# A change to a kernel

A Trainium2 kernel in raw Bass. Each change is traced through the code before it is run; then its result is given, and at the end why.

## The inputs

From the reference program:

~~~python
D_MODEL = 1024
BATCH = 1
SEQ = 256
DEPTH = 2
HEAD_DIM = 64
D_MIX = D_MODEL
RWKV_HEADS = (3 * D_MIX) // (8 * HEAD_DIM)
D_RWKV = RWKV_HEADS * HEAD_DIM
ATTN_HEADS = (3 * D_MIX) // (8 * HEAD_DIM)
D_ATTN = ATTN_HEADS * HEAD_DIM
D_CONV = D_MIX - D_RWKV - D_ATTN
DECAY_LORA = 32
ICLR_LORA = 32
GATE_LORA = 64
CONV_WIDTH = 31
DILATED_PATTERNS = ((128, 1), (512, 4), (2048, 16))
ATTN_BLOCK = 128
D_FF = 2816
NORM_EPS = 1e-6
RWKV_GN_EPS = 64e-5
CONV_LN_EPS = 1e-5
D_SHIFT = 3 * D_RWKV + DECAY_LORA + ICLR_LORA + GATE_LORA
D_IN = D_SHIFT + 3 * D_ATTN + 2 * D_CONV
DEPTH_2 = 1
D_MIX_2 = D_MODEL
ATTN_WIDTH = D_MIX_2 // 2
CONV_WIDTH_2 = D_MIX_2 // 4
POOL_WIDTH = D_MIX_2 - ATTN_WIDTH - CONV_WIDTH_2
N_ATTN_HEADS = ATTN_WIDTH // HEAD_DIM
POOL_WINDOWS = (2, 4, 8, 16)
N_POOL_GROUPS = len(POOL_WINDOWS)
POOL_GROUP = POOL_WIDTH // N_POOL_GROUPS
CONV_K = 3
MOBA_BLOCK = 256
MOBA_TOP_K = 3
NUM_BUCKETS = 32
MAX_DISTANCE = 1024
LN_EPS = 1e-5
NEG_INF = -1e30
def setup_inputs(seed=0):
    out = dict(first_inputs(seed))
    for name, value in second_inputs(seed + 1).items():
        if name != "x":
            out[name + "_2"] = value
    return out
def setup_inputs(seed=0):
    import zlib
    import numpy as np
    out = dict(_drawn_inputs(seed))
    spreads = {}
    factors = {'rwkv_w2': 4.036,
     'rwkv_k_k': 3.358,
     'rwkv_ln_b': 7.518,
     'attn_q_norm': 5.203,
     'attn_k_norm': 5.025,
     'conv_dw_b': 3.351,
     'conv_ln_b': 7.426,
     'ln1_g_2': 2.835}
    for name, (base, spread) in spreads.items():
        noise = np.random.default_rng([zlib.crc32(name.encode()), seed]).standard_normal(out[name].shape)
        drawn = base * np.exp(spread * noise) if base else spread * noise
        out[name] = __import__('jax').numpy.asarray(drawn.astype(out[name].dtype))
    for name, factor in factors.items():
        out[name] = (out[name] * factor).astype(out[name].dtype)
    return out
~~~

## The kernel

This version passes the check below. Parts that the changes do not touch are left out, as marked.

~~~python
from contextlib import ExitStack
import numpy as np
import concourse.bass as bass
from concourse import mybir
F32 = mybir.dt.float32
F32R = mybir.dt.float32r
ALU = mybir.AluOpType
ACT = mybir.ActivationFunctionType
AX = mybir.AxisListType.X
P = 128
SEQ, D, DEPTH = 256, 1024, 2
NT = SEQ // P
KC = D // P
# ... lines 14 to 19 left out
NH1, NH2 = 6, 8
# ... lines 21 to 31 left out
TILE2_SLOTS = ["up1", "down1", "gate0", "up0", "down0", "gate1", "up1", "down1", "gate0", "up0"]
OUT2_SLOTS = ["down0", "gate1", "up1", "down1"]
OUT2_PAIRS = (0, 2, 1, 3)
KINDS = ["gate", "up", "down"]
assert GROUPS == 11 and NCH == 23 and DEPTH == 2
R, K, V, LORA, AQ, AK, AV, CU, CG = 0, 3, 6, 9, 10, 13, 16, 19, 21
# ... lines 38 to 42 left out
    rows, at = {}, 0
# ... lines 44 to 50 left out
ROWS, NROWS = param_rows()
B_TAP2, B_BIAS, B_CONV, B_POOL, B_ROWS = 0, 44, 88, 94, 96
def constants():
# ... lines 54 to 61 left out
    parts = {
# ... lines 63 to 84 left out
    at, cols = 0, {}
# ... lines 86 to 94 left out
    hot = np.zeros((33, 384), np.float32)
    hot[bucket, np.arange(384)] = (d >= 0)
    hot[32] = np.where(d < 0, NEG, 0.0)
    heads = f(np.arange(12 * 64)[None, :] // 64 == np.arange(12)[:, None])
    return packed, cols, hot, heads
def chain_plan():
# ... lines 101 to 111 left out
    last = {}
# ... lines 113 to 143 left out
def build(nc, a, out):
    packed_cols = constants()[1]
    ctx = ExitStack()
    with ctx:
        def sb(name, shape):
            return ctx.enter_context(nc.sbuf_tensor(name, shape, F32))
# ... lines 150 to 152 left out
        used = {n: ctx.enter_context(nc.semaphore(f"used_{n}")) for n in KINDS}
# ... lines 154 to 161 left out
        tab_ones = ctx.enter_context(nc.semaphore("tab_ones"))
        tab_psum = ctx.enter_context(nc.semaphore("tab_psum"))
        tab_turned = ctx.enter_context(nc.semaphore("tab_turned"))
        biasrow_mm = ctx.enter_context(nc.semaphore("biasrow_mm"))
# ... lines 166 to 184 left out
        S = {n: ctx.enter_context(nc.semaphore(n)) for n in names}
        past = dict.fromkeys(names, 0)
# ... lines 187 to 195 left out
        row_now = sb("row_now", [P, P])
        par = sb("par", [P, P])
        lora_w = sb("lora_w", [P, 384])
        small = sb("small", [P, 96])
        hot = sb("hot", [33, 384])
# ... lines 201 to 203 left out
        hpair = ctx.enter_context(nc.sbuf_tensor("hT", [P, 2, KC, SEQ], F32R))
        hT = [hpair[:, i] for i in range(2)]
# ... lines 206 to 208 left out
        staged = {n: [over_work(f"{n}_{part}", 4096 * i + 2048 * j, 2048) for j, part in enumerate(("hi", "lo"))]
                  for i, n in enumerate(KINDS)}
        ffT = [over_work(f"ff_{part}", 12288 + 1024 * j, 2, 512) for j, part in enumerate(("hi", "lo"))]
        psum = [ctx.enter_context(nc.psum_tensor(f"bank{i}", [P, 512], F32)) for i in range(8)]
# ... lines 213 to 222 left out
        def const(name, parts=slice(0, P)):
            lo, hi = packed_cols[name]
            return cst[parts, lo:hi]
        ident, pairs, ones = const("ident"), const("pair"), const("ones")
# ... lines 227 to 240 left out
        gate, o = area(o, 3, SEQ)
# ... lines 242 to 251 left out
        SCALED_LAGS = (1, 2, 3, 4, 5)
        parts = [proj[:, K + 1:K + 3, 1:], proj[:, V:V + 2, 1:]]
# ... lines 254 to 288 left out
        tab, o = area(o, 64)
# ... lines 290 to 349 left out
        def last_kind(l, f):
            return "up" if (l, f) == (0, 1) else "gate"
        def ffn_fills(kind):
            return {"gate": GROUPS, "up": GROUPS, "down": GROUPS - 1, kind: GROUPS + 1}
# ... lines 354 to 361 left out
        def act_high(act, uses, sl, more=0, more_kind=0, kind=None, cols=2048):
            kind = kind or sl[:-1]
            act.wait_ge(loaded[sl], uses.now(sl, more) * 16)
            act.wait_ge(used[kind], uses.now(kind, more_kind))
            act.activation(staged[kind][0][:, 0:cols], slot[sl][:, 0:cols], ACT.Copy).then_inc(high[sl], 1)
        def dve_low(dve, uses, sl, more=0, kind=None, cols=2048):
            kind = kind or sl[:-1]
            dve.wait_ge(high[sl], uses.now(sl, more))
            dve.tensor_tensor(staged[kind][1][:, 0:cols], slot[sl][:, 0:cols], staged[kind][0][:, 0:cols].bitcast(F32),
                              ALU.subtract).then_inc(split[sl], 1)
        def tile_ready(pe, uses, sl, more=0):
            pe.wait_ge(split[sl], uses.now(sl, more) + 1)
        def products_done(eng, uses, kind, more=0):
            eng.wait_ge(used[kind], uses.now(kind, more) + 1)
        PASSES = ((0, 0), (0, 1), (1, 0))
        def product(pe, out_, lhs, rhs, first, last, **kw):
            for i, (l_, r_) in enumerate(PASSES):
                mm = pe.matmul(out_, lhs(l_), rhs(r_), start=first and i == 0, stop=last and i == 2, **kw)
            return mm
        def fill(sp, uses, name, src, more=0):
# ... lines 382 to 391 left out
        def sp_ffn(sp, uses, l, wg, g0, wu, u0, wd, last="gate"):
            def gu(g, par_, more=0):
                fill(sp, uses, f"gate{par_}", columns(wg, l, g * 256 + g0), more)
# ... lines 395 to 408 left out
            uses.ffn(last)
        def slots2_before(n):
            return TILE2_SLOTS[:n].count(TILE2_SLOTS[n])
        def kinds2_before(n):
            return [sl[:-1] for sl in TILE2_SLOTS[:n]].count(TILE2_SLOTS[n][:-1])
        def sp_tile2(sp, uses, n, w):
            fill(sp, uses, TILE2_SLOTS[n], columns(w, 0, STARTS2[n] * P), slots2_before(n))
# ... lines 416 to 431 left out
        def later(g):
            return not isinstance(g, int) or g >= 2
        def first_group(g, b):
            return isinstance(g, int) and g + b + past["summed"] == 0
        def opening(g):
            return isinstance(g, int) and g == 0
        def final(g):
            return isinstance(g, int) and g == GROUPS - 1
        def pe_ffn(pe, uses, f, n_norm, last="gate", gained=True, halves=True):
            b = f * GROUPS
            def wide(g, par_, more=0):
# ... lines 443 to 459 stand in the diff
                            mm.then_inc(S["gu_mm"], 1)
                    mm.then_inc(used[name], 1)
            def gu(g, par_, more=0):
                if halves:
                    return wide(g, par_, more)
                if later(g):
                    pe.wait_ge(S["ff_ready"], g + (b - 1) + past["ff_ready"])
# ... lines 467 to 478 stand in the diff
                tile_ready(pe, uses, f"down{par_}", more)
                kind = last if final_ else "down"
                w = [t_[:, :].rearrange("p (c n) -> p c n", n=D) for t_ in staged[kind]]
                def part(j, t, h):
                    at = slice(j * SEQ + t * P, j * SEQ + (t + 1) * P)
                    return product(pe, psum[4 + 2 * t + h][:, :], lambda p_: ffT[p_][:, par_, at],
                                   lambda p_: w[p_][:, j, h * 512:(h + 1) * 512], first and j == 0,
                                   final_ and j == 1, skip_group_check=True)
                if final_:
                    for t, h in HALVES:
                        part(0, t, h)
                        mm = part(1, t, h)
                        if (t, h) != HALVES[-1]:
                            mm.then_inc(S["half_done"], 1)
                else:
                    for j in range(2):
                        for t, h in HALVES:
                            mm = part(j, t, h)
                mm.then_inc(used[kind], 1)
# ... lines 498 to 508 left out
            uses.ffn(last)
        def act_ahead(act, uses, slots=("gate0", "up0")):
            for sl in slots:
                act_high(act, uses, sl)
        def dve_ahead(dve, uses, slots=("gate0", "up0")):
            for sl in slots:
                dve_low(dve, uses, sl)
        def act_ffn(act, uses, f, last):
            b = f * GROUPS
            def low_half(g, q, j):
                if j == 0:
                    act.wait_ge(S["gu_mm"], g * 2 + (2 * b + q + 1) + past["gu_mm"])
                else:
                    products_done(act, uses, ("gate", "up")[q], g)
                if not first_group(g, b):
                    act.wait_ge(S["summed"], g * 4 + (4 * b + 2 * q + j - 3) + past["summed"])
                act.activation(low[:, q, j * SEQ:(j + 1) * SEQ], psum[2 * q + j][:, SEQ:], ACT.Copy)\
                   .then_inc(S["low_copied"], 1)
            def group(g, par_, more):
                low_half(g, 0, 0)
                low_half(g, 0, 1)
                if not final(g):
                    act_high(act, uses, f"gate{1 - par_}", more + par_, g + 1)
                low_half(g, 1, 0)
                low_half(g, 1, 1)
                if opening(g):
                    act_high(act, uses, f"up{1 - par_}", more + par_, g + 1)
                act.wait_ge(S["summed"], g * 4 + (4 * b + 2) + past["summed"])
# ... lines 537 to 539 left out
                if not final(g):
                    if not opening(g):
                        act_high(act, uses, f"up{1 - par_}", more + par_, g + 1)
                    act_high(act, uses, f"down{par_}", more, g)
                else:
                    act_high(act, uses, f"down{par_}", more, g + 1, last)
                if uses.layer + f == 0 and isinstance(g, int) and g == 1:
                    act_bias_row(act)
                if uses.layer + f == 1 and isinstance(g, int) and g < 2:
                    act_bias_out(act, 2 * uses.layer + g)
            over_groups(act, group)
            uses.ffn(last)
# ... lines 552 to 562 left out
        def dve_ffn(dve, uses, f, last):
            b = f * GROUPS
            def sum_half(g, q, j):
                dve.wait_ge(S["low_copied"], g * 4 + (4 * b + 2 * q + j + 1) + past["low_copied"])
                at = slice(j * SEQ, (j + 1) * SEQ)
                dve.tensor_tensor(whole[:, q, at], psum[2 * q + j][:, 0:SEQ], low[:, q, at], ALU.add)\
                   .then_inc(S["summed"], 1)
            def group(g, par_, more):
                if not first_group(g, b):
# ... lines 572 to 574 left out
                if not final(g):
                    dve_low(dve, uses, f"gate{1 - par_}", more + par_)
                sum_half(g, 1, 0)
                sum_half(g, 1, 1)
                if opening(g):
                    dve_low(dve, uses, f"up{1 - par_}", more + par_)
                dve.wait_ge(S["summed"], g * 4 + (4 * b + 4) + past["summed"])
                dve.wait_ge(S["silu_done"], g + (b + 1) + past["silu_done"])
                dve_hidden(dve, whole[:, 1, :], par_, g, b, uses)
                if not final(g) and not opening(g):
                    dve_low(dve, uses, f"up{1 - par_}", more + par_)
                dve_low(dve, uses, f"down{par_}", more, last if final(g) else "down")
            over_groups(dve, group)
            uses.ffn(last)
        def dve_residual(dve, uses, scale, kind, n, halves=HALVES):
            for t, h in halves:
# ... lines 591 to 614 left out
        def dve_norm(dve, n, t, link):
            dve.wait_ge(S["rms_root"], NT * n + t + 1 + past["rms_root"])
            link(dve.reciprocal(rstd[:, 6 + t:7 + t], rstd[:, 4 + t:5 + t]))
            for at in (slice(0, D),) if t == 0 else (slice(0, 512), slice(512, D)):
                dve.tensor_scalar(hN[:, t, at], x[:, t, at], rstd[:, 6 + t:7 + t], None, ALU.mult)\
                   .then_inc(S["normed"], 1)
        def idle_products(pe, n):
            for _ in range(n):
                pe.matmul(psum[0][:, 0:P], ident, ident, start=True, stop=True)
        def keep_busy(pe, bank):
            pe.matmul(psum[bank][:, :], ident, cst[:, 0:512], start=True, stop=True)
            pe.matmul(psum[bank][:, 0:P], ident, cst[:, 0:P], start=True, stop=True)
        PLACES = [(2, 0), (1, 0), (4, 0), (5, 0), (6, 0), (7, 0), (4, 1), (5, 1)]
        TURN_ORDER = (0, 1, 2, 3, 6, 7, 4, 5)
        def turned_at(t, c, own):
            bank, half_ = PLACES[c] if own else (4 + c // 2, c % 2)
            return psum[bank][:, half_ * SEQ + t * P:half_ * SEQ + (t + 1) * P]
        def pe_turn(pe, n, src, ready, busy=True):
            for t in range(NT):
                for c in TURN_ORDER if ready == "normed" else range(KC):
# ... lines 635 to 649 left out
                    mm = pe.transpose(turned_at(t, c, ready == "normed"), src[:, t, c * P:(c + 1) * P], ident)
# ... lines 651 to 654 left out
        def turned_parts(gain):
            step = 1 if gain else 2
            return [(c, step) for c in range(0, KC, step)]
        def turned_bank(c, step):
            if step == 1:
                bank, half_ = PLACES[c]
                return psum[bank][:, half_ * SEQ:(half_ + 1) * SEQ].rearrange("p (c n) -> p c n", c=1)
            return psum[4 + c // 2][:, (c % 2) * SEQ:(c % 2 + step) * SEQ].rearrange("p (c n) -> p c n", c=step)
        def h_ready(pe, n, c, gained):
            pe.wait_ge(S["h_low"], (KC * n + c + 1 if gained else 4 * n + c // 2 + 1) + past["h_low"])
        def act_turned(act, n, gain):
            for c, step in turned_parts(gain):
                if gain:
                    act.wait_ge(S["turned"], KC * n + (1, 2, 5, 6, 7, 8, 8, 8)[c] + past["turned"])
                    if c >= 6:
                        act.wait_ge(S["h_low"], KC * n + c - 3 + past["h_low"])
                else:
                    act.wait_ge(S["turned"], KC * n + c + 2 + past["turned"])
                act.activation(hT[0][:, c:c + step, :], turned_bank(c, step), ACT.Copy,
                               scale=col(gain, c) if gain else 1.0).then_inc(S["h_high"], 1)
        def dve_turned(dve, n, gain):
            parts = turned_parts(gain)
            for i, (c, step) in enumerate(parts):
                dve.wait_ge(S["h_high"], len(parts) * n + i + 1 + past["h_high"])
# ... lines 679 to 684 stand in the diff
                if n >= 3:
                    pe.wait_ge(S["proj_ready"], n - 2 + past["proj_ready"])
                tile_ready(pe, uses, TILE2_SLOTS[n], slots2_before(n))
# ... lines 688 to 695 stand in the diff
                mm.then_inc(used[TILE2_SLOTS[n][:-1]], 1)
        def act_tile2(act, uses, n):
            act_high(act, uses, TILE2_SLOTS[n], slots2_before(n), kinds2_before(n))
        def dve_tile2(dve, uses, n):
            dve_low(dve, uses, TILE2_SLOTS[n], slots2_before(n))
        def dve_evict2(dve, uses, n):
            products_done(dve, uses, TILE2_SLOTS[n][:-1], kinds2_before(n))
# ... lines 703 to 705 left out
        def after_tiles2():
            uses = Uses(SECOND)
            uses.each(TILE2_SLOTS)
            return uses
        def pe_out(pe, uses, k, ready, slots, pairs_, steps=range(2)):
            if 0 in steps:
                ready(k)
                tile_ready(pe, uses, slots[k], 0)
            w = [t_[:, :].rearrange("p (c n) -> p c n", n=D) for t_ in staged[slots[k][:-1]]]
            def part(j, t, h):
                c = 2 * pairs_[k] + j
                return product(pe, psum[4 + 2 * t + h][:, :], lambda p_: hT[p_][:, c, t * P:(t + 1) * P],
                               lambda p_: w[p_][:, j, h * 512:(h + 1) * 512], k == 0 and j == 0,
                               k == 3 and j == 1, skip_group_check=True)
            if k == 3:
                for t, h in HALVES:
                    part(0, t, h)
                    mm = part(1, t, h)
                    if (t, h) != HALVES[-1]:
                        mm.then_inc(S["half_done"], 1)
            else:
                for j in steps:
                    for t, h in HALVES:
                        mm = part(j, t, h)
            if 1 in steps:
                mm.then_inc(used[slots[k][:-1]], 1)
        def act_mixed(act, lo, hi):
            act.activation(hT[0][:, lo:hi, :], mix[:, lo:hi, :], ACT.Copy).then_inc(S["mix_high"], 1)
        def dve_mixed(dve, lo, hi):
            dve.tensor_tensor(hT[1][:, lo:hi, :], mix[:, lo:hi, :], hT[0][:, lo:hi, :].bitcast(F32),
                              ALU.subtract).then_inc(S["mix_low"], 1)
        def half(h):
            return slice(64 * (h % 2), 64 * (h % 2) + 64)
        class PeAttention:
# ... lines 740 to 750 left out
            def turn(self, h):
# ... lines 752 to 755 left out
                for i in range(3):
                    mm = pe.transpose(psum[self.b_turn[h % n]][:, i * P:(i + 1) * P],
                                      self.logit[:, h % 2, i * P:(i + 1) * P], ident)
# ... lines 759 to 818 left out
        def chunk(k):
            return slice(CHUNK * k, CHUNK * (k + 1))
        def head(h):
            return slice(64 * h, 64 * h + 64)
        def bank_pair(c):
            return c // 2, slice((c % 2) * SEQ, (c % 2 + 1) * SEQ)
        def three(first):
            return [(psum[first][:, :].rearrange("p (a b) -> p a b", a=2), slice(0, 2)),
                    (psum[first + 1][:, 0:SEQ].rearrange("p (a b) -> p a b", a=1), slice(2, 3))]
# ... lines 828 to 862 left out
        def tokens(t):
            return slice(t * P, (t + 1) * P)
        def by_chunk(t, c):
            return slice(t * 192 + c * CHUNK, t * 192 + (c + 1) * CHUNK)
        def parity(a_):
            return a_.rearrange("p c (t k n) -> p k t c n", t=NT, k=2)
        def pe_tile(pe, uses, n, n_norm, parts=(0, 1)):
            if n >= 3 and parts[0] == 0:
                m = n - 3
                if m < SHIFTED:
                    pe.wait_ge(S["shifted"], 2 * m + 2 + past["shifted"])
                else:
                    pe.wait_ge(S["copied"], m - SHIFTED + 1 + past["copied"])
# ... lines 876 to 887 stand in the diff
            def loras():
                lora_in_ = proj[:, LORA, 1:]
                for c in range(3):
                    b, cols_ = bank_pair(c)
# ... lines 892 to 896 left out
            def turn(i):
                w, t, bank = TURNS[i]
                for c in range(3):
# ... lines 900 to 905 left out
                    mm = pe.transpose(psum[bank][:, c * P:(c + 1) * P], src, ident)
                mm.then_inc(S["tok_mm"], 1)
            pe_tile(pe, uses, 0, n_norm)
            pe_tile(pe, uses, 1, n_norm)
# ... lines 910 to 912 left out
            pe_tile(pe, uses, 2, n_norm)
            pe_tile(pe, uses, 3, n_norm)
# ... lines 915 to 918 left out
            pe_tile(pe, uses, 4, n_norm)
            pe_tile(pe, uses, 5, n_norm)
            pe.wait_ge(S["kk_rows"], 1 + past["kk_rows"])
            pe.wait_ge(S["iclr_sig"], 3 + past["iclr_sig"])
            for c in range(3):
                for t in range(NT):
                    mm = pe.transpose(psum[6 + c // 2][:, (c % 2) * SEQ + t * P:(c % 2) * SEQ + (t + 1) * P],
                                      kkrows[:, 3 * t + c, :], ident)
            mm.then_inc(S["kk_spread"], 1)
            pe_tile(pe, uses, 6, n_norm)
            pe_tile(pe, uses, 7, n_norm)
# ... lines 930 to 932 left out
            pe_tile(pe, uses, 8, n_norm)
# ... lines 934 to 947 left out
            pe_tile(pe, uses, 9, n_norm)
            def mats_of(g):
                for pair in range(2):
                    for side in range(2):
                        for p in (4 * g + 2 * pair, 4 * g + 2 * pair + 1):
# ... lines 953 to 955 left out
                            at = slice(256 * pair + 128 * side, 256 * pair + 128 * (side + 1))
                            for k in range(2):
                                rows_ = slice(t * P + CHUNK * k, t * P + CHUNK * (k + 1))
# ... lines 959 to 969 left out
            pe_tile(pe, uses, 10, n_norm)
# ... lines 971 to 1039 left out
            def values_of(t):
                for h in range(NH1):
                    for k in range(2):
                        pe.matmul(psum[k][half(h), by_chunk(t, h // 2)], tok[3][chunk(k), t, head(h)],
                                  mats[chunk(k), prob(t, h), 3, :], start=(t == 0 and h < 2), stop=False,
                                  skip_group_check=True)
# ... lines 1046 to 1055 left out
            for ch in range(4):
                t, rows_ = ch // 2, chunk(ch % 2)
                if ch % 2 == 0:
                    pe.wait_ge(S["pav_done"], t + 1 + past["pav_done"])
                    for h in range(NH1):
                        for k in range(2):
                            mm = pe.matmul(psum[4 + t][chunk(k), head(h)], inv[chunk(k), prob(t, h), :],
                                           pav[chunk(k), t, head(h)], start=(h == 0), stop=True,
                                           skip_group_check=True)
# ... lines 1065 to 1072 left out
                if ch < 3:
# ... lines 1074 to 1082 left out
                    for pr in range(3):
                        at = slice(pr * P, (pr + 1) * P)
                        mm = pe.matmul(bank[:, at], tok[1][rows_, t, at], satok[rows_, t, at], start=False, stop=True,
                                       skip_group_check=True)
# ... lines 1087 to 1102 left out
            def out_unit(k, i):
# ... lines 1104 to 1110 left out
                if i == 7:
                    mm.then_inc(used[kind], 1)
# ... lines 1113 to 1154 left out
        def act_mix(act, uses):
# ... lines 1156 to 1185 left out
            for v, at in ((psum[3][:, :].rearrange("p (a b) -> p a b", a=2), slice(0, 2)),
                          (psum[5][:, SEQ:].rearrange("p (a b) -> p a b", a=1), slice(2, 3))):
                act.activation(gate[:, at, :], v, ACT.Copy).then_inc(S["gate_copied"], 1)
# ... lines 1189 to 1224 left out
            def scaled_lag(i):
                lag, part = SCALED_LAGS[i], parts[i % 4]
# ... lines 1227 to 1307 left out
        def dve_mix(dve, uses, link):
# ... lines 1309 to 1466 left out
            for k in range(2):
                dve.wait_ge(S["y_sq"], k + 1 + past["y_sq"])
                dve.tensor_tensor(yg[:, k, :].rearrange("p (t c n) -> p t c n", t=NT, c=3),
                                  psum[k][:, 0:384].rearrange("p (t c n) -> p t c n", t=NT, c=3), parity(gate)[:, k], mult)\
# ... lines 1471 to 1484 left out
            for k in range(2):
                dve.wait_ge(S["mix_high"], k + 2 + past["mix_high"])
                dve.tensor_tensor(parity(hT[1][:, 0:3, :])[:, k], parity(mix[:, 0:3, :])[:, k],
                                  parity(hT[0][:, 0:3, :])[:, k].bitcast(F32), sub).then_inc(S["mix_low"], 1)
# ... lines 1489 to 1497 left out
            dve_mixed(dve, 6, KC)
            uses.each(OUT_SLOTS)
        def pool_mixer(pool, link):
# ... lines 1501 to 1505 left out
            part, acc = proj[:, CG:CG + 2, 1:], mix[:, 6:8, :]
            def per_channel(name, i, n):
                at = ROWS[name] + 2 * i
                return par[:, at:at + 2].unsqueeze(2).broadcast_to([P, 2, n])
            link(pool.tensor_tensor(part, z, per_channel("conv_dw_w", CONV_W - 1, SEQ), mult))
            link(pool.tensor_tensor(acc, part, per_channel("conv_dw_b", 0, SEQ), add))
            for lag in range(1, CONV_W):
                n = SEQ - lag
                if lag in SCALED_LAGS:
                    i = SCALED_LAGS.index(lag)
                    pool.wait_ge(S["conv_part"], i + 1 + past["conv_part"])
                    pool.tensor_tensor(acc[:, :, lag:], acc[:, :, lag:], parts[i % 4][:, :, lag:], add)\
                        .then_inc(S["conv_added"], 1)
                    pool.wait_ge(S["conv_added"], i + 1 + past["conv_added"])
                else:
                    link(pool.tensor_tensor(part[:, :, lag:], z[:, :, 0:n],
                                            per_channel("conv_dw_w", CONV_W - 1 - lag, n), mult))
                    link(pool.tensor_tensor(acc[:, :, lag:], acc[:, :, lag:], part[:, :, lag:], add))
            pool.sem_inc(S["conv_acc"], 1)
            pool.wait_ge(S["cl_ready"], 1 + past["cl_ready"])
            pool.tensor_tensor(proj[:, CG:CG + 2, 1:], acc, acc, mult).then_inc(S["cl_sq"], 1)
        def dve_pick_gain(dve, l):
            dve.tensor_scalar(row_now[0:8, :], rows[0:8, bass.ds(l, 1), :].rearrange("p a b -> p (a b)"), 1.0, None,
                              ALU.mult).then_inc(S["gain_picked"], 1)
        def dve_gain_turned(dve):
            dve.wait_ge(S["gain_psum"], 1 + past["gain_psum"])
            dve.tensor_copy(par[:, 0:8], psum[3][:, 0:8]).then_inc(S["gain_ready"], 1)
            dve.wait_ge(S["gain_ready"], 1 + past["gain_ready"])
        def dve_pick_rows(dve, l):
            dve.wait_ge(rows_in, 16 * N_ROW_DMAS)
            one = lambda a_: a_.rearrange("p a b -> p (a b)")
            dve.tensor_scalar(row_now[0:NROWS, :], one(rows[0:NROWS, bass.ds(l, 1), :]), 1.0, None, ALU.mult)\
               .then_inc(S["rows_picked"], 1)
        def dve_rows_turned(dve):
            dve.wait_ge(S["params_psum"], 1 + past["params_psum"])
            dve.tensor_copy(par[:, 0:NROWS], psum[3][:, 0:NROWS]).then_inc(S["params_ready"], 1)
            dve.wait_ge(S["params_ready"], 1 + past["params_ready"])
            at = ROWS["shift_mu"]
            dve.tensor_scalar(omm, par[:, at:at + 10], -1.0, 1.0, ALU.mult, ALU.add)
            dve.tensor_tensor(gqk, col("attn_q_norm"), col("attn_k_norm"), ALU.mult).then_inc(S["mu_ready"], 1)
        ROW_SOURCES = [(ROWS[n], a[n].rearrange("l (r p) -> r l p", p=P)) for n in
                       ("norm_mix", "norm_ffn2", "shift_mu", "rwkv_w0", "rwkv_a0", "rwkv_k_k",
                        "rwkv_k_a", "rwkv_ln_w", "rwkv_ln_b", "conv_dw_b", "conv_ln_w", "conv_ln_b")]
        ROW_SOURCES += [(ROWS["rwkv_r_k"], a["rwkv_r_k"].rearrange("l (r h) p -> r l (h p)", h=2)),
# ... lines 1550 to 1592 left out
        def pe_second(pe, uses):
            pe.wait_ge(second_in, 16 * N_SECOND)
            pe.wait_ge(S["summed"], past["summed"])
            pe.transpose(psum[0][:, 0:88], rows2[0:88, 0, :], ident[0:88, 0:88])
            pe.transpose(psum[0][:, 128:128 + B_ROWS], rows2[0:B_ROWS, 1, :], ident[0:B_ROWS, 0:B_ROWS])\
              .then_inc(S["params_psum"], 1)
            pe_turn(pe, 0, x, "x_updated")
            pe.wait_ge(S["params_ready"], 1 + past["params_ready"])
            attention = PeAttention(pe, Q2, K2, avtok2, logit2, probT2, BANKS2)
            def tokens_of(k):
                if k:
                    pe.wait_ge(S["tok_copied"], 1 + past["tok_copied"])
                for t in range(NT):
                    for c in range(2):
                        mm = pe.transpose(psum[7][:, (2 * t + c) * P:(2 * t + c + 1) * P],
                                          proj[:, V2 + 2 * k + c, 1 + t * P:1 + (t + 1) * P], ident)
                mm.then_inc(S["tok_mm"], 1)
            def proj_done(n):
                pe.wait_ge(S["proj_ready"], n + past["proj_ready"])
            def ready(k):
                pe.wait_ge(S["mix_low"], k + 1 + past["mix_low"])
# ... lines 1614 to 1622 stand in the diff
            pe_tile2(pe, uses, 2, 1)
            attention.score(1)
            pe_tile2(pe, uses, 3, 0)
            proj_done(3)
            tokens_of(0)
            attention.turn(0)
            pe_tile2(pe, uses, 3, 1)
# ... lines 1630 to 1632 left out
            pe_tile2(pe, uses, 4, 0)
            attention.turn(1)
            pe_tile2(pe, uses, 4, 1)
            attention.value(1)
            attention.score(3)
            for n, h in ((5, 2), (6, 3)):
                pe_tile2(pe, uses, n, 0)
                attention.turn(h)
                pe_tile2(pe, uses, n, 1)
                attention.value(h)
            pe_tile2(pe, uses, 7, 0)
            proj_done(7)
            attention.score(4)
            pe_tile2(pe, uses, 7, 1)
            attention.score(5)
            pe_tile2(pe, uses, 8, 0)
# ... lines 1649 to 1651 left out
            pe_tile2(pe, uses, 8, 1)
# ... lines 1653 to 1655 left out
            pe_tile2(pe, uses, 9, 0)
            attention.turn(5)
            pe_tile2(pe, uses, 9, 1)
# ... lines 1659 to 1676 left out
            uses.each(TILE2_SLOTS)
            uses.each(OUT2_SLOTS)
            pe_turn(pe, 1, x, "ln")
            pe_ffn(pe, uses, 0, 1, gained=False, halves=False)
# ... lines 1681 to 1817 left out
        def dve_second(dve, uses, link):
# ... lines 1819 to 1823 left out
            dve.tensor_copy(par2c, psum[0][:, 216:224]).then_inc(S["params_ready"], 1)
# ... lines 1825 to 1915 left out
        def pool_second(pool, link):
# ... lines 1917 to 1920 left out
            pool.wait_ge(S["params_ready"], 1 + past["params_ready"])
# ... lines 1922 to 1925 left out
            part = proj[:, CC2:CC2 + 2, 1:]
# ... lines 1927 to 1933 left out
            p_ = proj[:, PI2:PI2 + 2, 1:]
# ... lines 1935 to 1945 left out
            pool.tensor_tensor(u, v, p_, ALU.subtract).then_inc(S["pool_ready"], 1)
# ... lines 1947 to 1950 left out
        def _(sp):
# ... lines 1952 to 1967 left out
            pitch = NH2 * 384
            sp.dma_start(bias2, bass.AP(scratch, P - 1, [[pitch - 1, P], [384, NH2], [1, 2 * P]])).then_inc(bias_in, 16)
            for n in range(6, 10):
                sp_tile2(sp, uses, n, a["w_in_2"])
            uses.each(TILE2_SLOTS)
# ... lines 1973 to 1975 left out
        def _(pool):
# ... lines 1977 to 1980 left out
            pool.memset(tab[32:33, 0:NH2], 1.0).then_inc(tab_ones, 1)
            load_rows(pool)
            link = Chain(pool, S["pool_link"])
            for l in range(DEPTH):
                layer_begins(l)
                pool.wait_ge(S["params_ready"], 1 + past["params_ready"])
# ... lines 1987 to 1990 left out
        def _(act):
            act.dma_start(cst[:, 0:P], a["consts"][:, 0:P]).then_inc(ident_in, 16)
            act.dma_start(rows[0:8, :, :], a["norm_ffn1"].rearrange("l (r p) -> r l p", p=P)).then_inc(gain_in, 16)
            act.dma_start(tab[0:NH2, 32:64], a["rel_bias_2"]).then_inc(tab_in, 16)
            act.dma_start(hot[:, :], a["hot"]).then_inc(tab_in, 16)
            act.wait_ge(setup_done, 1)
            for l in range(DEPTH):
# ... lines 1998 to 2005 left out
                act.wait_ge(S["gain_ready"], 1 + past["gain_ready"])
                act_turned(act, 0, "norm_ffn1")
                act_ahead(act, uses, ("up0",))
                act_ffn(act, uses, 0, "gate")
                act_ahead(act, uses, PROJ_SLOTS[:1])
                act_norm(act, 1)
                act.wait_ge(S["params_ready"], 1 + past["params_ready"])
# ... lines 2013 to 2020 left out
                act_ahead(act, uses, ("up0",))
# ... lines 2022 to 2025 left out
        def _(dve):
# ... lines 2027 to 2031 left out
            dve.tensor_copy(tab[0:32, 0:NH2], psum[0][0:32, 256:256 + NH2]).then_inc(tab_turned, 1)
            link = Chain(dve, S["dve_link"])
            for l in range(DEPTH):
# ... lines 2035 to 2037 left out
                if l:
                    dve_ahead(dve, uses, ("gate0",))
                    dve_residual(dve, uses, 0.5, last_kind(l - 1, 1), -1, HALVES[:3])
                dve_norm(dve, 0, 0, link)
                if l:
                    dve_residual(dve, uses, 0.5, last_kind(l - 1, 1), -1, HALVES[3:])
                dve_gain_turned(dve)
                dve_norm(dve, 0, 1, link)
                if l == 0:
                    dve_ahead(dve, uses, ("gate0",))
                dve_turned(dve, 0, "norm_ffn1")
                if l == 0:
                    dve.wait_ge(biasrow_mm, 1)
                    dve.tensor_copy(spread, psum[3][0:NH2, 0:384]).then_inc(spread_ready, 1)
                dve_ahead(dve, uses, ("up0",))
                dve_ffn(dve, uses, 0, "gate")
                dve_pick_rows(dve, l)
                dve_ahead(dve, uses, PROJ_SLOTS[:1])
                dve_residual(dve, uses, 0.5, "gate", 0, HALVES[:3])
                dve_norm(dve, 1, 0, link)
                dve_residual(dve, uses, 0.5, "gate", 0, HALVES[3:])
                dve_rows_turned(dve)
                dve_norm(dve, 1, 1, link)
                dve_turned(dve, 1, "norm_mix")
                dve_ahead(dve, uses, PROJ_SLOTS[1:2])
                dve_mix(dve, uses, link)
                dve_ahead(dve, uses, ("gate0",))
# ... lines 2065 to 2069 left out
                dve_ahead(dve, uses, ("up0",))
# ... lines 2071 to 2074 left out
        def _(pe):
            for n in KINDS:
                pe.sem_inc(used[n], 1)
            pe.wait_ge(ident_in, 16)
            idle_products(pe, 8)
            pe.wait_ge(tab_in, 32)
            pe.transpose(psum[0][0:32, 256:256 + NH2], tab[0:NH2, 32:64], ident[0:NH2, 0:NH2]).then_inc(tab_psum, 1)
            for l in range(DEPTH):
                layer_begins(l)
                uses = Uses(l)
                pe.wait_ge(S["gain_picked"], 1 + past["gain_picked"])
                if l:
                    pe.wait_ge(S["summed"], past["summed"])
                pe.transpose(psum[3][:, 0:8], row_now[0:8, :], ident[0:8, 0:8]).then_inc(S["gain_psum"], 1)
                pe_turn(pe, 0, hN, "normed", busy=l > 0)
                if l == 0:
                    pe.wait_ge(tab_turned, 1)
                    pe.wait_ge(tab_ones, 1)
                    pe.wait_ge(S["gain_ready"], 1)
                    pe.matmul(psum[3][0:NH2, 0:384], tab[0:33, 0:NH2], hot[:, :], start=True, stop=True)\
                      .then_inc(biasrow_mm, 1)
                    idle_products(pe, 7)
                pe_ffn(pe, uses, 0, 0)
                pe.wait_ge(S["rows_picked"], 1 + past["rows_picked"])
                pe.transpose(psum[3][:, 0:NROWS], row_now[0:NROWS, :], ident[0:NROWS, 0:NROWS])\
                  .then_inc(S["params_psum"], 1)
                if l == 0:
                    pe.wait_ge(consts_in, 16)
                pe_turn(pe, 1, hN, "normed")
                pe_mix(pe, uses, 1, l)
                pe_turn(pe, 2, hN, "normed")
                pe_ffn(pe, uses, 1, 2, last_kind(l, 1))
            layer_begins(SECOND)
# ... lines 2108 to 2114 left out
def kernel(**inputs):
# ... lines 2116 to 2118 left out
    packed, _, hot, heads = constants()
    arrays = {f"in_{n}_dram": np.ascontiguousarray(inputs[n]) for n in INS}
    arrays["in_consts_dram"] = packed
    arrays["in_hot_dram"] = hot
    arrays["in_heads_dram"] = heads
    args = {n: nc.dram_tensor(f"in_{n}_dram", arrays[f"in_{n}_dram"].shape, F32, kind="ExternalInput").ap()
            for n in INS + ["consts", "hot", "heads"]}
# ... lines 2126 to 2129 left out
~~~

## The check

Each version is built for the chip and then run in the instruction-level simulator with its race detector on. The run must end, and the outputs must be finite and agree with the reference within bounds. A version can fail by a data race, a semaphore race, a deadlock, NaN or inf, wrong values, a read of memory that it has not written, or a refusal by the build. The simulator fills memory that was never written with NaN and refuses most reads of bytes that still belong to an earlier tile. The race detector takes semaphore waits and drains, with what follows from them, as order. Queue order serves between TensorE's matmuls and transposes, except in the row-tile case below; on another engine it does not order a compute instruction's write after an earlier compute instruction's read, whatever the distance. It also counts as data races, when nothing orders them, two engines on one PSUM bank and 32-partition quadrant, reads included; two matmuls from different row tiles of one tiling mode into one bank and quadrant; and two Pool instructions in which different Q7 cores both read or both write the same 16 partitions, the cores being counted from each operand's start partition. A wait on an engine's compute instruction covers its earlier compute instructions. Most reads of SBUF or PSUM bytes last written under another tensor's name are refused, padding included.

## Change 1, to the kernel above

~~~diff
--- before.py
+++ after.py
@@ -443,17 +443,31 @@
                 for q, name in enumerate(("gate", "up")):
                     tile_ready(pe, uses, f"{name}{par_}", more)
                     w = [t_[:, :].rearrange("p (c n) -> p c n", n=256) for t_ in staged[name]]
+                    if opening(g) and q == 0:
+                        if not first_group(g, b):
+                            pe.wait_ge(S["summed"], g * 4 + (4 * b - 2) + past["summed"])
+                        for c in range(KC):
+                            h_ready(pe, n_norm, c, gained)
+                            for j in range(2):
+                                pe.matmul(psum[j][:, :], w[0][:, c, j * P:(j + 1) * P], hpair[:, :, c, :],
+                                          start=c == 0, stop=False)
+                            for j in range(2):
+                                mm = pe.matmul(psum[j][:, 0:SEQ], w[1][:, c, j * P:(j + 1) * P], hT[0][:, c, :],
+                                               start=False, stop=c == KC - 1)
+                                if (c, j) == (KC - 1, 0):
+                                    mm.then_inc(S["gu_mm"], 1)
+                        mm.then_inc(used[name], 1)
+                        continue
                     for j in range(2):
                         if not first_group(g, b):
                             pe.wait_ge(S["summed"], g * 4 + (4 * b + 2 * q + j - 3) + past["summed"])
                         elif (q, j) == (1, 1):
                             pe.wait_ge(spread_ready, 1)
                         bank = psum[2 * q + j]
+                        at = slice(j * P, (j + 1) * P)
                         for c in range(KC):
-                            if isinstance(g, int) and g == 0 and name == "gate" and j == 0:
-                                h_ready(pe, n_norm, c, gained)
-                            at = slice(j * P, (j + 1) * P)
                             pe.matmul(bank[:, :], w[0][:, c, at], hpair[:, :, c, :], start=c == 0, stop=False)
+                        for c in range(KC):
                             mm = pe.matmul(bank[:, 0:SEQ], w[1][:, c, at], hT[0][:, c, :], start=False,
                                            stop=c == KC - 1)
                         if j == 0:
@@ -467,12 +481,14 @@
                 for name, bank in (("gate", psum[par_]), ("up", psum[2 + par_])):
                     tile_ready(pe, uses, f"{name}{par_}", more)
                     w = [t_[:, :].rearrange("p (c n) -> p c n", n=256) for t_ in staged[name]]
-                    for j in range(2):
-                        for c in range(KC):
-                            if isinstance(g, int) and g == 0 and name == "gate" and j == 0:
-                                h_ready(pe, n_norm, c, gained)
-                            mm = product(pe, bank[:, j * SEQ:(j + 1) * SEQ], lambda p_: w[p_][:, c, j * P:(j + 1) * P],
-                                         lambda p_: hT[p_][:, c, :], c == 0, c == KC - 1)
+                    by_c = opening(g) and name == "gate"
+                    for j, c in [(j, c) for c in range(KC) for j in range(2)] if by_c else \
+                            [(j, c) for j in range(2) for c in range(KC)]:
+                        if by_c and j == 0:
+                            h_ready(pe, n_norm, c, gained)
+                        mm = product(pe, bank[:, j * SEQ:(j + 1) * SEQ], lambda p_: w[p_][:, c, j * P:(j + 1) * P],
+                                     lambda p_: hT[p_][:, c, :], c == 0 and not (by_c and j), c == KC - 1,
+                                     skip_group_check=by_c)
                     mm.then_inc(used[name], 1)
             def down(g, par_, more=0, first=False, final_=False):
                 pe.wait_ge(S["ff_ready"], g + (b + 1) + past["ff_ready"])
@@ -679,6 +695,15 @@
                 dve.scalar_tensor_tensor(hT[1][:, c:c + step, :], turned_bank(c, step), col(gain, c) if gain else 1.0,
                                          hT[0][:, c:c + step, :].bitcast(F32),
                                          ALU.mult, ALU.subtract).then_inc(S["h_low"], 1)
+        def pe_tile2_first(pe, uses):
+            tile_ready(pe, uses, TILE2_SLOTS[0], 0)
+            w = [t_[:, :].rearrange("p (c n) -> p c n", n=256) for t_ in staged[TILE2_SLOTS[0][:-1]]]
+            for c in range(KC):
+                h_ready(pe, 0, c, False)
+                for i in range(2):
+                    mm = product(pe, psum[4][:, i * SEQ:(i + 1) * SEQ], lambda p_: w[p_][:, c, i * P:(i + 1) * P],
+                                 lambda p_: hT[p_][:, c, :], (c, i) == (0, 0), c == KC - 1, skip_group_check=True)
+            mm.then_inc(used[TILE2_SLOTS[0][:-1]], 1)
         def pe_tile2(pe, uses, n, part):
             bank = psum[4 + n % 3]
             if part == 0:
@@ -688,8 +713,6 @@
             w = [t_[:, :].rearrange("p (c n) -> p c n", n=256) for t_ in staged[TILE2_SLOTS[n][:-1]]]
             at = slice(part * P, (part + 1) * P)
             for c in range(KC):
-                if n == 0 and part == 0:
-                    h_ready(pe, 0, c, False)
                 mm = product(pe, bank[:, part * SEQ:(part + 1) * SEQ], lambda p_: w[p_][:, c, at],
                              lambda p_: hT[p_][:, c, :], c == 0, c == KC - 1)
             if part == 1:
@@ -876,12 +899,13 @@
             tile_ready(pe, uses, TILE_SLOTS[n], slots_before(n))
             width = P if n == LAST else 256
             w = [t_[:, 0:KC * width].rearrange("p (c n) -> p c n", n=width) for t_ in staged[tile_kind(n)]]
-            for i in parts:
-                for c in range(KC):
-                    if n == 0 and i == 0:
-                        h_ready(pe, n_norm, c, True)
-                    mm = product(pe, psum[n % 3][:, i * SEQ:(i + 1) * SEQ], lambda p_: w[p_][:, c, i * P:(i + 1) * P],
-                                 lambda p_: hT[p_][:, c, :], c == 0, c == KC - 1)
+            for i, c in [(i, c) for i in parts for c in range(KC)] if n else \
+                    [(i, c) for c in range(KC) for i in parts]:
+                if n == 0 and i == 0:
+                    h_ready(pe, n_norm, c, True)
+                mm = product(pe, psum[n % 3][:, i * SEQ:(i + 1) * SEQ], lambda p_: w[p_][:, c, i * P:(i + 1) * P],
+                             lambda p_: hT[p_][:, c, :], c == 0 and (i == 0 or n > 0), c == KC - 1,
+                             skip_group_check=n == 0)
             if n == LAST or parts[-1] == 1:
                 mm.then_inc(used[tile_kind(n)], 1)
         def pe_mix(pe, uses, n_norm, l):
@@ -1614,9 +1638,9 @@
             def out_(k, steps=range(2)):
                 pe_out(pe, outs, k, ready, OUT2_SLOTS, OUT2_PAIRS, steps)
             outs = after_tiles2()
-            for n in range(2):
-                for part in range(2):
-                    pe_tile2(pe, uses, n, part)
+            pe_tile2_first(pe, uses)
+            for part in range(2):
+                pe_tile2(pe, uses, 1, part)
             pe_tile2(pe, uses, 2, 0)
             proj_done(2)
             attention.score(0)
~~~

### Trace

1. Hunks in the diff's order.
 - `wide`: for `opening(g) and q == 0` the loop becomes c outer, j inner, on psum[0] and psum[1]. There is one `summed` wait, and the `gu_mm` and `used["gate"]` increments are restated. For other groups, high and low products become two c loops.
 - Narrow `gu`: the gate of the opening group runs c outer, j inner in bank `psum[par_]`, with one start flag and `skip_group_check`.
 - New `pe_tile2_first`: both halves of psum[4], c outer. It replaces `pe_tile2` for n = 0.
 - `pe_tile2`: its `h_ready` for n = 0 goes.
 - `pe_tile`: n = 0 runs c outer, i inner in psum[0], with one start.
 - `pe_second`: calls the new helper, then both parts of tile 1.

2. Semaphore counts in `wide`. Was the `summed` wait weakened? The old waits at g = 0, q = 0 were 4b-3 for j = 0 and 4b-2 for j = 1. The new one is `g * 4 + (4 * b - 2)`, the larger, placed before both banks. In the very first group `first_group` skips it, as before. `gu_mm` rises once, on the matmul with (c, j) = (7, 0), the last one into psum[0]. `used[name]` rises on (7, 1), the last into psum[1]. ACT's `low_half(0, 0, 0)` waits for `gu_mm` and reads psum[0]; `low_half(0, 0, 1)` waits through `products_done` and reads psum[1]. Matmuls complete in program order, so the counts and what they cover stand. The `continue` skips, for q = 0, the j loop and the `used[name]` increment after it, which the new branch restates; the `spread_ready` wait belongs to (q, j) = (1, 1) and remains.

3. Accumulation in `wide`. Each j has a bank of its own. At c = 0 `start=c == 0` covers 512 columns, so the flag clears each bank's bits and overwrites it. The low product then adds into columns 0:256 with start False, and c = 1 to 7 add. The sums are over the same terms as before.

4. What do psum[0] and psum[1] hold when this loop begins? `pe_turn(pe, 0, hN, "normed", ...)` has run, and its places come from `PLACES = [(2, 0), (1, 0), (4, 0), (5, 0), (6, 0), (7, 0), (4, 1), (5, 1)]`. Chunk 0 is in psum[2][:, 0:256], chunk 1 in psum[1][:, 0:256], chunk 2 in psum[4], and so on. None is in bank 0. Bank 1 therefore holds the transposed chunk 1, which must survive until its readers are done.

5. Who reads chunk 1? For a gain, `turned_parts` gives step 1. `act_turned` at c = 1 reads `turned_bank(1, 1)`, that is psum[1][:, 0:256], and increments `h_high`. `dve_turned` at i = 1 waits for `h_high` of 2 (n = 0), reads the same psum[1] range in `scalar_tensor_tensor`, and increments `h_low` to 2.

6. PE by hand at l = 0, f = 0, n_norm = 0, past = 0. `tile_ready` for gate0 waits on `split`. There is no `summed` wait, since `first_group(0, 0)` holds.
 - c = 0: `h_ready` waits for `h_low` >= KC*0 + 0 + 1 = 1, met by DVE's chunk 0 instruction. j = 0 writes psum[0]. j = 1 writes psum[1][:, 0:512] with start True.
 - c = 1: `h_ready` waits for `h_low` >= 2, after bank 1 has been overwritten.
 - c = 7: waits for 8, and the last two low products close the banks.
 So the write of psum[1] at c = 0 needs `h_low` of 1 only, while DVE's read of psum[1] is the instruction that makes it 2.

7. Does something else close it? `tile_ready` for gate0 rests on `split`, raised by `dve_ahead(dve, uses, ("gate0",))`, which at l = 0 stands before `dve_turned`; it says nothing of chunk 1. The waits on `tab_turned`, `tab_ones` and `gain_ready` are for earlier DVE, Pool and DVE work: `tab_turned` precedes the layer loop and `gain_ready` precedes `dve_norm(dve, 0, 1, link)`. `biasrow_mm` is a PE increment, and DVE waits for it only after `dve_turned`. `idle_products` writes psum[0] and waits for nothing. In the other direction DVE at chunk 1 waits only for ACT's `h_high`, and ACT for `turned`, which PE raised in the transposes. Nothing makes the reads precede the matmul or the matmul precede the reads.

8. How did the earlier loop keep this apart? With j outer, all eight `h_ready` waits came within j = 0 on bank 0, so `h_low` >= 8 held before the first write of bank 1. The reordering takes that away. Banks 2 and 3 are first written at q = 1, after all eight waits, so chunk 0 in bank 2 stays safe.

9. Consequence on the machine: PE writes bank 1 over all partitions while ACT or DVE may be reading the same bank and quadrants. The Trainium skill's page "PSUM — Partial Sum Buffer" says that two engines in one bank and quadrant at once raise a collision error, reads included. Beyond that, the matmul can destroy chunk 1 before DVE has formed its low part, or before ACT has formed the high part. DVE's read at least comes after its own increment of `h_low` to 1, the very value PE waits for, so that wait orders the two on no schedule.

10. Narrow `gu`, in the second program with gained False. Its turned chunks lie in psum[4 + c // 2], while it writes psum[0] at g = 0; no overlap. The start at (c 0, j 0) clears the bank's bits, so j = 1 with start False overwrites columns 256:512 at its first pass and adds afterwards. The later start for `up` is in psum[2]. This one closes at `c == 0 and not (by_c and j)`.

11. `pe_tile2_first`: psum[4] holds chunks 0 and 1. `h_ready(pe, 0, 0, False)` waits for `h_low` of 0 // 2 + 1 = 1, and with step 2 that DVE instruction has read both chunks. ACT's read of the pair comes before it through `h_high`. Bank 4 is free when written. Start is at (0, 0) only, and the half i = 1 finds clear bits. Tile 1 in bank 5 follows all the waits, the last being c = 7 with 4. `used` rises once, as before. Removing `h_ready` from `pe_tile2` leaves no n = 0 call in the printed lines.

12. `pe_tile` for n = 0: both halves are in psum[0], which is not among PLACES. The flag `c == 0 and (i == 0 or n > 0)` clears once; the other half overwrites at its first pass. `parts` is (0, 1) in the printed call, and `used` is incremented after the last one. For n > 0 the order is as before.

13. The non-opening branch of `wide` runs all high products and then all low products in one bank; the same terms, and start stays at the first. No fault there.

14. Weighing: the accumulation flags and counts are sound, and the changes on banks 0 and 4 hold. The fault met first is in the opening gate group of layer 0: the matmul into psum[1] at c = 0, j = 1 is unordered with the ACT and DVE reads of transposed chunk 1. It would recur in the other gained FFN calls by the same layout. Wrong values could follow, but the forecast is that the race detector reports the conflict on bank 1.

Verdict before the run: it fails with a data race (chance of passing: 3 in 100).

### Result

The version failed with a data race.

~~~text
PsumBankConflict: PSUM bank conflict (core 0): PE WRITE(bank1) and the earlier Activation READ(bank1) both use PSUM bank 1, partitions 0-31, and nothing orders them: the earlier instruction is Activation instruction #17 and engine PE is only synchronized with Activation instructions through #16.
Prior Instruction I-1022 : ACT Activation wait:S[turned]>=2 out=[dt.float32r@hT_set+256:[[4096, 128], [1, 256]]] in=[dt.float32@bank1_set:[[512, 128], [1, 256]], 0, dt.float32@par_set+1:[[128, 128], [1, 1]], 0] func=ActivationFunctionType.Copy  update:S[h_high]++1
Current Instruction I-4948 :  PE Matmult out=[dt.float32@bank1_set:[[512, 128], [1, 512]]] in=[dt.float32r@hT_set:[[4096, 128], [2048, 2], [1, 256]], dt.float32r@gate_hi_50_set+128:[[2048, 128], [1, 128]]] start_tensor_calc=True stop_tensor_calc=False tile_size=(128, 128) tile_position=(0, 0) 
~~~

## Trying a fix

Step 6 found it. Activation #17, with `S[turned]>=2`, `hT_set+256` and `par_set+1`, is `act_turned` at c = 1. The PE write, with `gate_hi_50_set+128` and `hT_set` at offset 0, is c = 0, j = 1. `h_low` of 1 covers Activation only through #16, so the first bank 1 write needs `h_low` of 2.

~~~diff
--- before.py
+++ after.py
@@ -450,4 +450,6 @@
                             h_ready(pe, n_norm, c, gained)
                             for j in range(2):
+                                if (c, j) == (0, 1):
+                                    h_ready(pe, n_norm, 1, gained)
                                 pe.matmul(psum[j][:, :], w[0][:, c, j * P:(j + 1) * P], hpair[:, :, c, :],
                                           start=c == 0, stop=False)
~~~

The added wait asks for `KC * n_norm + 2`, which DVE raises after its own and ACT's read of chunk 1 in bank 1. Both readers are then ordered before the write, in every gained FFN call. Neither needs this matmul, since the transposes are already issued, so no deadlock is expected. No count changes. A second fault in the reordered tiles or in left-out lines remains possible, but the trace found those parts sound. Chance of passing: 91 in 100.

The patched version passed the check.

The pass confirms that `h_low` of 2 orders both reads of chunk 1 before the first write of bank 1; the patched version was not run on a chip. The patch cures the fault and keeps every reordered loop. It gives up some overlap: at c = 0 the j = 1 product and both low products now stand behind chunk 1. Another place to mend is `PLACES`, with chunk 1 in a bank that this loop first writes at q = 1, provided that the bank's other writes and reads stay ordered.

## Why change 1 failed

The deciding rule comes from the check: two engines on one PSUM bank and quadrant need an order, reads included. The Trainium skill's page "PSUM — Partial Sum Buffer" agrees: a collision error and wrong reads. Chunk 1 could also be overwritten before it is read. Before the change, j was outer, so all eight `h_ready` waits came on `psum[0]` ahead of bank 1. By that page the hazard is real on a chip too (not run there).

The trace in hindsight. The forecast was right, by the right cause. Steps 5 and 6 decided it, and they hold: DVE's read of chunk 1 is the instruction that raises `h_low` to 2, and the c = 0, j = 1 matmul had only 1 behind it. The targets 4b-3 and 4b-2, the eight waits in step 8 and the 4 at c = 7 in step 11 hold on a recount. Step 10's last sentence misnames a flag: `c == 0 and not (by_c and j)` is the condition that starts the accumulation, and the one that closes it is `c == KC - 1`. The verdict does not rest on it.

The failing run stops at this first conflict, so it settles neither the recurrence claimed in step 14 nor, by itself, steps 10 to 12. The patched version leaves the narrow `gu`, `pe_tile2_first` and `pe_tile` as the change made them and passes, which supports those steps in the simulator.

To carry over. When a loop over chunks is moved outside a loop over PSUM banks, list what each bank still holds at its first write, and check that the waits now before that write cover every other engine's read of it.
